# A change to a kernel

A Trainium2 kernel in Tile for eight cores. Each change is traced through the code before it is run; then its result is given, and at the end why.

## The inputs

From the reference program:

~~~python
D_MODEL = 1024
BATCH = 1
SEQ = 1024
DEPTH = 1
GRID_W = 64
CTX_LEN = 256
EPS = 1e-6
RG_WIDTH = D_MODEL
RG_BLOCKS = 16
RG_BLOCK = RG_WIDTH // RG_BLOCKS
RG_C = 8.0
CONV_W = 4
CONV_PAD_LEFT = 2
ML_WIDTH = D_MODEL
ML_HEADS = 4
ML_HEAD_DIM = ML_WIDTH // ML_HEADS
ML_QKV_BLOCK = 4
ML_CHUNK = 64
N_IN = 2 * RG_WIDTH + 2 * ML_WIDTH + 2 * D_MODEL
D_FF = int(math.ceil(8 * D_MODEL / 3 / 256)) * 256
kernel_name = "hybrid_rglru_mlstm_dit_block"
~~~

The reference program's inputs, by name, type and shape, before any split over the cores:

~~~text
x: bfloat16 [1, 1024, 1024]
c: bfloat16 [1, 1024]
ctx: bfloat16 [1, 256, 1024]
c_ctx: bfloat16 [1024]
w_mod: bfloat16 [1, 1024, 6144]
b_mod: bfloat16 [1, 6144]
norm1_g: bfloat16 [1, 1024]
norm2_g: bfloat16 [1, 1024]
w_in: bfloat16 [1, 1024, 6144]
rg_conv_w: bfloat16 [1, 4, 1024]
rg_conv_b: bfloat16 [1, 1024]
rg_wa: bfloat16 [1, 2, 16, 64, 64]
rg_ba: bfloat16 [1, 2, 1024]
rg_wx: bfloat16 [1, 2, 16, 64, 64]
rg_bx: bfloat16 [1, 2, 1024]
rg_lambda: bfloat16 [1, 2, 1024]
ml_conv_w: bfloat16 [1, 4, 1024]
ml_conv_b: bfloat16 [1, 1024]
ml_wq: bfloat16 [1, 256, 4, 4]
ml_wk: bfloat16 [1, 256, 4, 4]
ml_wv: bfloat16 [1, 256, 4, 4]
ml_wi: bfloat16 [1, 2, 3072, 4]
ml_bi: bfloat16 [1, 2, 4]
ml_wf: bfloat16 [1, 2, 3072, 4]
ml_bf: bfloat16 [1, 2, 4]
ml_norm_g: bfloat16 [1, 1024]
ml_skip: bfloat16 [1, 1024]
w_branch_rg: bfloat16 [1, 1024, 1024]
w_branch_ml: bfloat16 [1, 1024, 1024]
w_out: bfloat16 [1, 1024, 1024]
w_ffn_in: bfloat16 [1, 1024, 5632]
w_ffn_out: bfloat16 [1, 2816, 1024]
final_norm_g: bfloat16 [1024]
~~~

## The kernel

This version passes the check below. Parts that the changes do not touch are left out, as marked.

~~~python
from contextlib import ExitStack
import ml_dtypes
import numpy as np
import concourse.bass as bass
import concourse.tile as tile
from concourse import mybir
BF = mybir.dt.bfloat16
F32 = mybir.dt.float32
FR = mybir.dt.float32r
AF = mybir.ActivationFunctionType
ALU = mybir.AluOpType
AX = mybir.AxisListType
ET = mybir.EngineType
ALL = ("core_a", "core_b", "hbm")
PAIR = ("core_a", "core_b")
GROUP = [list(range(8))]
EPS = 1e-6
NEG = -1.0e30
NJ = 11
D_FF = 2816
def input_shard_spec():
    return {
        "w_mod": (None, None, ALL),
        "b_mod": (None, ALL),
        "rg_conv_w": (None, None, ALL),
        "rg_conv_b": (None, ALL),
        "rg_wa": (None, None, ALL, None, None),
        "rg_wx": (None, None, ALL, None, None),
        "rg_ba": (None, None, ALL),
        "rg_bx": (None, None, ALL),
        "rg_lambda": (None, None, ALL),
        "ml_bi": (None, "hbm", PAIR),
        "ml_bf": (None, "hbm", PAIR),
        "ml_norm_g": (None, ALL),
        "ml_skip": (None, ALL),
    }
def _consts():
# ... lines 38 to 41 left out
    for d in range(2):
        ok = (i[:, None] <= i[None, :]) if d == 0 else (i[:, None] >= i[None, :])
        f32[d, :, 0:128] = ok
        f32[d, 127 if d == 0 else 0, 128:256] = 1.0
        p = np.array([0, 1] + [2 + n for n in range(8)]) if d == 0 else np.array([1, 0] + [9 - n for n in range(8)])
        before = p[:, None] < p[None, :]
# ... lines 48 to 50 left out
        b16[d, :, 0:512] = np.tile(mst.T, (1, 4))
        b16[d, :, 512:1024] = np.tile(mst, (1, 4))
# ... lines 53 to 58 left out
def kernel(tc, ins, outs):
    nc = tc.nc
    V, S, P, T, Y = nc.vector, nc.scalar, nc.gpsimd, nc.tensor, nc.sync
    pid = nc.partition_id()
# ... lines 63 to 70 left out
    with es:
        ps = es.enter_context(tc.psum_pool(name="ps", bufs=8))
        K = es.enter_context(tc.sbuf_pool(name="keep", bufs=1))
        A = es.enter_context(tc.sbuf_pool(name="arena", bufs=1))
        def bank(dt=F32, shape=None):
            return ps.tile(shape or [128, 512], dt, name="bank", tag="bank")
        def at(kb, shape, dt, name, bufs=None):
            return A.tile(shape, dt, name=name, offset=int(kb * 1024), bufs=bufs)
        def exchange(dst, src, stream, **pat):
            with tc.collective(replica_groups=GROUP, shared_outs=[dst], sems=1, stream=stream) as cc:
                (r,) = cc.sems
                inc = cc.remote_dma_broadcast_einops(dst, src, remote_sem=r, **pat)
                cc.wait_inc(r, inc, acquire=[dst])
        hp = pid // 2
        x_t = at(12, [128, 1024], BF, "x_t")
        Y.dma_start(out=x_t[:], in_=ins["x"][0].rearrange("(r c) e -> c r e", c=64)[bass.ds(pid * 8, 8), :, :])
        cx_t = at(14, [32, 1024], BF, "cx_t")
        Y.dma_start(out=cx_t[:], in_=ins["ctx"][0, bass.ds(pid * 32, 32), :])
        cst = K.tile([128, 288], BF, name="cst")
        S.dma_start(out=cst[:], in_=t_cs[:, :])
        identb, onesb, bmask = cst[:, 0:128], cst[:, 128:256], cst[:, 256:288]
        va = K.tile([128, 128], BF, name="va")
        V.memset(va[:], 0.0)
        S.dma_start(out=va[0:8, :], in_=ins["c"][0].rearrange("(k p) -> k p", p=128))
        S.dma_start(out=va[8:16, :], in_=ins["c_ctx"][:].rearrange("(k p) -> k p", p=128))
        Y.dma_start(out=va[16:22, :], in_=ins["b_mod"][0].rearrange("(k p) -> k p", p=128))
        Y.dma_start(out=va[22:30, :], in_=ins["norm1_g"][0].rearrange("(k p) -> k p", p=128))
        wm = at(0, [128, 8, 768], BF, "wm")
        wmv = ins["w_mod"][0].rearrange("(k p) n -> p k n", p=128)
        for q in range(2):
            Y.dma_start(out=wm[:, 4 * q : 4 * q + 4], in_=wmv[:, 4 * q : 4 * q + 4])
        S.dma_start(out=va[30:38, :], in_=ins["norm2_g"][0].rearrange("(k p) -> k p", p=128))
        S.dma_start(out=va[38:46, :], in_=ins["final_norm_g"][:].rearrange("(k p) -> k p", p=128))
        identf = K.tile([128, 128], F32, name="identf")
        S.dma_start(out=identf[:], in_=t_ci[:, :])
        win = ins["w_in"][0].rearrange("(k p) n -> p k n", p=128)
        w1 = at(18, [128, 8, 256], BF, "w1")
        Y.dma_start(out=w1[:], in_=win[:, :, bass.ds(hp * 256 + 2048, 256)])
        w1r = at(22, [128, 8, 128], BF, "w1r")
        Y.dma_start(out=w1r[:], in_=win[:, :, bass.ds(pid * 128, 128)])
        vb = K.tile([128, 128], BF, name="vb")
        V.memset(vb[:], 0.0)
        for b in range(2):
            Y.dma_start(out=vb[4 + 4 * b : 8 + 4 * b, :], in_=ins["ml_conv_w"][0, :, bass.ds(hp * 256 + b * 128, 128)])
        Y.dma_start(out=vb[13:15, :], in_=ins["ml_conv_b"][0, bass.ds(hp * 256, 256)].rearrange("(b n) -> b n", b=2))
        Y.dma_start(out=vb[0:4, :], in_=ins["rg_conv_w"][0])
        Y.dma_start(out=vb[12:13, :], in_=ins["rg_conv_b"][:, :])
        Y.dma_start(out=vb[15:17, :], in_=ins["rg_ba"][0])
        Y.dma_start(out=vb[17:19, :], in_=ins["rg_bx"][0])
        Y.dma_start(out=vb[19:21, :], in_=ins["rg_lambda"][0])
        Y.dma_start(out=vb[21:22, :], in_=ins["ml_norm_g"][:, :])
        Y.dma_start(out=vb[22:23, :], in_=ins["ml_skip"][:, :])
        w4 = K.tile([128, 3, 2, 4], BF, name="w4")
        for q, nm in enumerate(("ml_wq", "ml_wk", "ml_wv")):
            for b in range(2):
                Y.dma_start(out=w4[:, q, b, :], in_=ins[nm][0, bass.ds(hp * 64 + b * 32, 32)].rearrange("n i o -> (n i) o"))
        wgt = K.tile([128, 2, 3, 2, 2, 4], BF, name="wgt")
        for g, nm in enumerate(("ml_wi", "ml_wf")):
            for q in range(3):
                for b in range(2):
                    Y.dma_start(
                        out=wgt[:, g, q, b, :, :],
                        in_=ins[nm][0, :, bass.ds(hp * 256 + b * 128 + q * 1024, 128), :].rearrange("d c h -> c d h"),
                    )
        gbias = K.tile([128, 2], BF, name="gbias")
        Y.dma_start(out=gbias[:, 0:1], in_=ins["ml_bi"][0, 0, :].partition_broadcast(128))
        Y.dma_start(out=gbias[:, 1:2], in_=ins["ml_bf"][0, 0, :].partition_broadcast(128))
        rgw = at(41, [128, 2, 2, 128], BF, "rgw")
        V.memset(rgw[:], 0.0)
        for g, nm in enumerate(("rg_wa", "rg_wx")):
            for b in range(2):
                Y.dma_start(
                    out=rgw[b * 64 : b * 64 + 64, :, g, b * 64 : b * 64 + 64],
                    in_=ins[nm][0, :, b].rearrange("d i o -> i d o"),
                )
        w2 = at(108, [128, 8, 4, 128], BF, "w2")
        for b, base in enumerate((1024, 3072, 4096, 5120)):
            Y.dma_start(out=w2[:, :, b, :], in_=win[:, :, bass.ds(pid * 128 + base, 128)])
        dcf = at(44, [128, 366], F32, "dcf")
        Y.dma_start(out=dcf[:], in_=t_cf[bass.ds(d * 128, 128), :])
        dcb = at(46, [128, 1024], BF, "dcb")
        Y.dma_start(out=dcb[:], in_=t_cb[bass.ds(d * 128, 128), :])
        epsf = K.tile([128, 1], F32, name="epsf")
        V.memset(epsf[:], EPS)
        onesf = K.tile([128, 128], F32, name="onesf")
        V.memset(onesf[:], 1.0)
        mine = K.tile([128, 8, 160], BF, name="mine")
        gat = at(88, [128, 2, 8, 4, 160], BF, "gat")
        for h in range(2):
            pt = bank(BF, [128, 4, 160])
            for k in range(4):
                kk = 4 * h + k
                T.transpose(pt[:, k, 0:128], x_t[:, kk * 128 : kk * 128 + 128], identb)
                T.transpose(pt[:, k, 128:160], cx_t[:, kk * 128 : kk * 128 + 128], identb[0:32, 0:32])
            V.tensor_copy(mine[:, 4 * h : 4 * h + 4, :], pt[:])
            exchange(
                gat[:, h].rearrange("p r k t -> p r (k t)"),
                mine[:, 4 * h : 4 * h + 4, :].rearrange("p k t -> p (k t)"),
                f"x{h}",
                repeat="R p f -> S p R f",
            )
        xT = mine[:, :, 0:128]
        pv = bank(BF, [128, 128])
        T.transpose(pv[:], va[:], identb)
        vA = K.tile([128, 128], F32, name="vA")
        V.tensor_copy(vA[:], pv[:])
        sil = K.tile([128, 8, 2], BF, name="sil")
        S.activation(sil[:].rearrange("p k c -> p c k"), vA[:, 0:16].rearrange("p (c k) -> p c k", c=2), AF.Silu)
        ss = K.tile([128, 2], F32, name="ss")
        V.memset(ss[:], 1.0)
        junk = at(26, [128, 1024], BF, "junk")
        S.activation(junk[:], x_t[:], AF.Square, accum_out=ss[:, 0:1])
        junk2 = at(28, [32, 1024], BF, "junk2")
        V.scalar_tensor_tensor(junk2[:], cx_t[:], 1.0, cx_t[:], op0=ALU.mult, op1=ALU.mult, accum_out=ss[0:32, 1:2])
        mmine = K.tile([128, 14], F32, name="mmine")
        rs = mmine[:, 12:14]
        S.activation(rs, ss[:], AF.Sqrt, scale=1.0 / 1024, bias=epsf[:])
        V.reciprocal(rs, rs)
        pm = bank()
        for j in range(6):
            for k in range(8):
                T.matmul(pm[:, 2 * j : 2 * j + 2], wm[:, k, j * 128 : (j + 1) * 128], sil[:, k, :], start=(k == 0), stop=(k == 7))
        V.tensor_tensor(
            mmine[:, 0:12].rearrange("p (j c) -> p j c", c=2),
            pm[:, 0:12].rearrange("p (j c) -> p j c", c=2),
            vA[:, 16:22].unsqueeze(2).to_broadcast([128, 6, 2]),
            op=ALU.add,
        )
        mall = K.tile([128, 8, 14], F32, name="mall")
        exchange(mall[:], mmine[:], "mods", repeat="R p f -> S p R f")
        pvb = bank(BF, [128, 128])
        T.transpose(pvb[:], vb[:], identb)
        vB = K.tile([128, 128], F32, name="vB")
        V.tensor_copy(vB[:], pvb[:])
        kap = K.tile([128, 2], F32, name="kap")
        S.activation(kap[:], vB[:, 19:21], AF.Exp, scale=-1.0)
        S.activation(kap[:], kap[:], AF.Ln, bias=1.0)
        nkap = K.tile([128, 2], F32, name="nkap")
        V.tensor_scalar(nkap[:], kap[:], -4.0, None, op0=ALU.mult)
        V.tensor_scalar(kap[:], kap[:], 4.0, None, op0=ALU.mult)
        hb = K.tile([128, 4], F32, name="hb")
        V.tensor_scalar(hb[:], vB[:, 15:19], 0.5, None, op0=ALU.mult)
        ngh = K.tile([128, 2], F32, name="ngh")
        V.tensor_scalar(ngh[:], vB[:, 21:23], 0.5, None, op0=ALU.mult)
        gbf = K.tile([128, 2], F32, name="gbf")
        V.tensor_copy(gbf[:], gbias[:])
        cdr = at(36, [128, 4, 128], BF, "cdr")
        cdm = at(32, [128, 2, 4, 128], FR, "cdm")
        for b in range(2):
            for j in range(4):
# ... lines 221 to 235 left out
        for q in range(3):
            for b in range(2):
                T.transpose(pbt[:, 2 * q + b, :], bd[q][b], identb)
        bdt = at(38.5, [128, 6, 128], BF, "bdt")
        V.tensor_copy(bdt[:], pbt[:])
        pqk = bank()
        for b in range(2):
            T.matmul(pqk[:, b * 128 : (b + 1) * 128], bdt[:, b, :], bdt[:, 2 + b, :], start=True, stop=True)
        mqk = at(40, [128, 2, 128], FR, "mqk")
        V.tensor_scalar(mqk[:], pqk[:, 0:256].rearrange("p (b n) -> p b n", b=2), 1.0 / 16, None, op0=ALU.mult)
        bdv = at(43, [128, 2, 128], FR, "bdv")
        for b in range(2):
            V.tensor_copy(bdv[:, b, :], bd[2][b])
        wgo = K.tile([128, 3, 2, 4, 2, 2], BF, name="wgo")
        for g in range(2):
            for b in range(2):
                for q in range(3):
                    V.tensor_scalar(
                        wgo[:, q, b, :, :, g],
                        wgt[:, g, q, b].rearrange("p d h -> p h d"),
                        1.0 / 32 if q == 1 else 0.5,
                        None,
                        op0=ALU.mult,
# ... lines 259 to 261 left out
        for b in range(2):
            T.matmul(pg[:, 32 * b : 32 * b + 16], bdt[:, b, :], wgf[:, 0, b, :], start=True, stop=False)
            T.matmul(pg[:, 32 * b : 32 * b + 16], bdt[:, 2 + b, :], wgf[:, 1, b, :], start=False, stop=True)
            T.matmul(pg[:, 32 * b + 16 : 32 * b + 32], bdt[:, 4 + b, :], wgf[:, 2, b, :], start=True, stop=True)
        gxu = K.tile([128, 64], FR, name="gxu")
        V.tensor_copy(gxu[:], pg[:, 0:64])
        gat32 = at(48, [128, 8, 1280], FR, "gat32")
        for k in range(8):
            (V.tensor_copy if k % 2 else S.copy)(gat32[:, k, 0:1024].rearrange("p (r t) -> p r t", r=8), gat[:, k // 4, :, k % 4, 0:128])
            (V.tensor_copy if k % 2 else S.copy)(gat32[:, k, 1024:1280].rearrange("p (r t) -> p r t", r=8), gat[:, k // 4, :, k % 4, 128:160])
        mvt = K.tile([128, 8, 12], F32, name="mvt")
        V.tensor_copy(mvt[:], mall[:, :, 0:12])
        mv = mvt[:].rearrange("p r (i c) -> p (r i) c", c=2)
        g1n, g2n, gfn = vA[:, 22:30], vA[:, 30:38], vA[:, 38:46]
        s1 = K.tile([128, 8, 2], F32, name="s1")
        for c in range(2):
            V.scalar_tensor_tensor(s1[:, :, c], mv[:, 8:16, c], 1.0, g1n, op0=ALU.add, op1=ALU.mult)
        shb = K.tile([128, 8, 2], BF, name="shb")
        V.tensor_copy(shb[:], mv[:, 0:8, :])
        wl = at(116, [128, 8, 256], FR, "wl")
        wc = at(124, [128, 8, 256], FR, "wc")
        wlr = at(132, [128, 8, 128], BF, "wlr")
        wcr = at(134, [128, 8, 128], BF, "wcr")
        for k in range(8):
            V.tensor_scalar(wl[:, k], w1[:, k], s1[:, k, 0:1], None, op0=ALU.mult)
            S.activation(wc[:, k], w1[:, k], AF.Copy, scale=s1[:, k, 1:2])
        for k in range(8):
            P.tensor_scalar(wlr[:, k], w1r[:, k], s1[:, k, 0:1], None, op0=ALU.mult)
            P.tensor_scalar(wcr[:, k], w1r[:, k], s1[:, k, 1:2], None, op0=ALU.mult)
        s2 = K.tile([128, 8], F32, name="s2")
        V.scalar_tensor_tensor(s2[:], mv[:, 32:40, 0], 1.0, g2n, op0=ALU.add, op1=ALU.mult)
        gate1h = K.tile([128, 8], F32, name="gate1h")
        V.tensor_scalar(gate1h[:], mv[:, 16:24, 0], 0.5, None, op0=ALU.mult)
        sh2, gate2 = mv[:, 24:32, 0], mv[:, 40:48, 0]
        rsb = at(183.5, [128, 1280], F32, "rsb")
        ub = at(136, [128, 2, 1288], FR, "ub")
        rb = at(188.5, [128, 1288], BF, "rb")
        z8 = K.tile([128, 8], F32, name="z8")
        P.memset(z8[:], 0.0)
        for t in (ub[:, 0], ub[:, 1], rb[:]):
            P.tensor_copy(t[:, 0:2], z8[:, 0:2])
            P.tensor_copy(t[:, 1026:1029], z8[:, 0:3])
            P.tensor_copy(t[:, 1285:1288], z8[:, 0:3])
        def evac(o, hh):
            n = 256 if hh == 2 else 512
            t = at(191.25, [128, 512], F32, "ev", bufs=2)
            V.tensor_tensor(t[:, 0:n], o[:, 0:n], rsb[:, 512 * hh : 512 * hh + n], op=ALU.mult)
            return t[:, 0:n]
        def proj(b, hh):
            n = 256 if hh == 2 else 512
            o = bank()
            for k in range(8):
                if b < 2:
                    T.matmul(o[:, 0:n], (wc if hh == 2 else wl)[:, k, b * 128 : b * 128 + 128], gat32[:, k, 512 * hh : 512 * hh + n], start=(k == 0), stop=(k == 7))
                else:
                    rhs = gat[:, k // 4, :, k % 4, 128:160] if hh == 2 else gat[:, k // 4, 4 * hh : 4 * hh + 4, k % 4, 0:128]
                    T.matmul(o[:, 0:n], (wcr if hh == 2 else wlr)[:, k, :], rhs, start=(k == 0), stop=(k == 7))
            return o
        def proj_out(o, b, hh):
            t = evac(o, hh)
            bi = bias[:, b, (1 if hh == 2 else 0) : (2 if hh == 2 else 1)]
            if hh == 2:
                dst = ub[:, b, 1029:1285] if b < 2 else rb[:, 1029:1285]
                S.activation(dst, t, AF.Identity, bias=bi)
            elif b < 2:
                S.activation(ub[:, b, 2 + 512 * hh : 2 + 512 * hh + 512], t, AF.Identity, bias=bi)
            else:
                dst = rb[:, 2:1026].rearrange("p (r c) -> p c r", c=64)[:, 32 * hh : 32 * hh + 32, :]
                S.activation(dst, t.rearrange("p (c r) -> p c r", r=16), AF.Identity, bias=bi)
        for h in range(2):
            o = bank()
            for r_ in range(4):
                T.matmul(o[:, r_ * 128 : (r_ + 1) * 128], mall[:, 4 * h + r_, 12:13].to_broadcast([128, 128]), identf[:], start=True, stop=True)
            V.tensor_copy(rsb[:, 512 * h : 512 * h + 512], o[:])
        o = bank()
        for r_ in range(8):
            T.matmul(o[:, r_ * 32 : (r_ + 1) * 32], mall[0:32, r_, 13:14].to_broadcast([32, 128]), identf[0:32, 0:32], start=True, stop=True)
        V.tensor_copy(rsb[:, 1024:1280], o[:, 0:256])
        pb = bank()
        for b in range(3):
            for k in range(8):
                wsrc = w1[:, k, b * 128 : b * 128 + 128] if b < 2 else w1r[:, k, :]
                T.matmul(pb[:, 2 * b : 2 * b + 2], wsrc, shb[:, k, :], start=(k == 0), stop=(k == 7))
        bias = K.tile([128, 3, 2], F32, name="bias")
        V.tensor_copy(bias[:], pb[:, 0:6].rearrange("p (j c) -> p j c", c=2))
        def mat(kb, nm, name):
            t = at(kb, [128, 8, 1024], BF, name)
            for h in range(4):
                Y.dma_start(out=t[:, 2 * h : 2 * h + 2], in_=ins[nm][0].rearrange("(k p) n -> p k n", p=128)[:, 2 * h : 2 * h + 2])
            return t
        fsrc = ins["w_ffn_in"][0].rearrange("(k p) n -> p k n", p=128)
        fofs = [88, 96, 104, 48, 56, 64, 72, 80, 120, 128, 0]
        wfi = {}
        def ffn_in(j):
            t = at(fofs[j], [128, 8, 2, 256], BF, f"wfi{j}")
            for g in range(2):
                Y.dma_start(out=t[:, :, g, :], in_=fsrc[:, :, g * D_FF + 256 * j : g * D_FF + 256 * j + 256])
            wfi[j] = t
        gofs = [8, 16, 24, 32, 40, 112]
        wfo = {}
        def ffn_out(j):
            n = 4 if j < 5 else 2
            t = at(gofs[j], [128, n, 1024], BF, f"wfo{j}")
            for a in range(0, n, 2):
                r0 = 512 * j + 128 * a
                Y.dma_start(out=t[:, a : a + 2, :], in_=ins["w_ffn_out"][0, r0 : r0 + 256, :].rearrange("(a p) n -> p a n", p=128))
            wfo[j] = t
        wbr = mat(0, "w_branch_rg", "wbr")
        wbm = mat(16, "w_branch_ml", "wbm")
        for b in range(2):
            for hh in (0, 1, 2):
                proj_out(proj(b, hh), b, hh)
        def conv(buf, i, seg):
            o = bank()
            base, n = (1027, 256) if seg == 2 else (512 * seg, 512)
            for j in range(4):
                T.matmul(o[:, 0:n], cdr[:, j, :] if i == 0 else cdm[:, i - 1, j, :], buf[:, base + j : base + j + n], start=(j == 0), stop=(j == 3))
            return o, n
        segpos = {0: 256, 1: 768, 2: 0}
        xc = at(146.25, [128, 2, 1280], FR, "xc")
        xcb = at(156.25, [128, 2, 1280], BF, "xcb")
        def mlconv(b):
            for seg in (0, 1, 2):
                o, n = conv(ub[:, b], 1 + b, seg)
                p0 = segpos[seg]
                S.activation(xc[:, b, p0 : p0 + n], o[:, 0:n], AF.Silu, bias=mlcb[:, b : b + 1])
                P.tensor_copy(xcb[:, b, p0 : p0 + n], xc[:, b, p0 : p0 + n])
        mlconv(0)
        proj_out(proj(2, 0), 2, 0)
        mlconv(1)
        for hh in (1, 2):
            proj_out(proj(2, hh), 2, hh)
        pgt = bank()
        for c in range(10):
            u0 = 1029 + 128 * c if c < 2 else 2 + 128 * (c - 2)
            for b in range(2):
                T.matmul(pgt[:, c * 16 : c * 16 + 16], xc[:, b, c * 128 : (c + 1) * 128], gxu[:, 32 * b : 32 * b + 16], start=(b == 0), stop=False)
                T.matmul(pgt[:, c * 16 : c * 16 + 16], ub[:, b, u0 : u0 + 128], gxu[:, 32 * b + 16 : 32 * b + 32], start=False, stop=(b == 1))
        gpm = K.tile([128, 8, 10, 2], F32, name="gpm")
        V.tensor_copy(gpm[:], pgt[:, 0:160].rearrange("p (c s g) -> p s c g", s=8, g=2))
        gpa = K.tile([128, 8, 20], F32, name="gpa")
        exchange(gpa[:], gpm[:].rearrange("p s c g -> p s (c g)"), "gates", rearrange="R p S f -> S p R f")
        pb = bank()
        for b in range(4):
            for k in range(8):
                T.matmul(pb[:, 2 * b : 2 * b + 2], w2[:, k, b, :], shb[:, k, :], start=(k == 0), stop=(k == 7))
        bias2 = K.tile([128, 4], F32, name="bias2")
        V.tensor_copy(bias2[:], pb[:, 0:8:2])
        halfb = K.tile([128, 4], F32, name="halfb")
        V.tensor_scalar(halfb[:], bias2[:], 0.5, None, op0=ALU.mult)
        w2s = w2
        for k in range(8):
            P.tensor_scalar(w2s[:, k], w2[:, k], s1[:, k, 0:1], None, op0=ALU.mult)
        big = at(48, [128, 8, 1280], F32, "big")
        xr = big[:, 6, :]
        xrb = at(188.5, [128, 1280], BF, "xrb")
        for seg in (2, 0, 1):
            o, n = conv(rb[:], 0, seg)
            p0 = segpos[seg]
            S.activation(xr[:, p0 : p0 + n], o[:, 0:n], AF.Identity, bias=rgcb)
        P.tensor_copy(xrb[:], xr)
        qt = at(161.25, [128, 2, 1024], FR, "qt")
        for b in range(2):
            for hh in range(2):
# ... lines 426 to 447 left out
        hdd = [big[:, 7, :], big[:, 0, :]]
        def rg_tanh(dd):
            for g in range(2):
                for p0, n in ((0, 256), (256, 512), (768, 512)):
                    o = bank()
                    T.matmul(o[:, 0:n], rgw[:, dd, g, :], xrb[:, p0 : p0 + n], start=True, stop=True)
                    S.activation(th[dd][:, g, p0 : p0 + n], o[:, 0:n], AF.Tanh, scale=0.5, bias=hb[:, 2 * g + dd : 2 * g + dd + 1])
        def rg1(dd):
            thr, thi = th[dd][:, 0, :], th[dd][:, 1, :]
            S.activation(ta, thr, AF.Tanh, scale=kap[:, dd : dd + 1], bias=kap[:, dd : dd + 1])
            S.activation(aa, thr, AF.Exp, scale=nkap[:, dd : dd + 1], bias=nkap[:, dd : dd + 1])
            P.tensor_tensor(thr, aa, aa, op=ALU.mult)
        def rg2(dd):
            thr, thi = th[dd][:, 0, :], th[dd][:, 1, :]
            V.scalar_tensor_tensor(thr, thr, 1.0, ta, op0=ALU.add, op1=ALU.mult)
            S.activation(ta, thr, AF.Sqrt, scale=0.25)
            V.scalar_tensor_tensor(thi, thi, 1.0, xr, op0=ALU.add, op1=ALU.mult)
            P.tensor_tensor(thi, thi, ta, op=ALU.mult)
        def rg3(dd):
            thi, hd = th[dd][:, 1, :], hdd[dd]
            if dd == 0:
                V.tensor_tensor_scan(hd, aa, thi, 0.0, op0=ALU.mult, op1=ALU.add)
            else:
                V.tensor_tensor_scan(hd[:, 255::-1], aa[:, 255::-1], thi[:, 255::-1], 0.0, op0=ALU.mult, op1=ALU.add)
                V.tensor_tensor_scan(hd[:, 1279:255:-1], aa[:, 1279:255:-1], thi[:, 1279:255:-1], hd[:, 0:1], op0=ALU.mult, op1=ALU.add)
        rg_tanh(0)
        rg_tanh(1)
# ... lines 475 to 478 left out
        def lat_proj(b, hh):
            o = bank()
            for k in range(8):
                T.matmul(o[:], w2s[:, k, b, :], gat[:, k // 4, 4 * hh : 4 * hh + 4, k % 4, 0:128], start=(k == 0), stop=(k == 7))
            return evac(o, hh)
        bun = at(136, [128, 8, 5, 128], BF, "bun")
        def fill_thm(hh):
            S.activation(thm[:, 512 * hh : 512 * hh + 512], lat_proj(1, hh), AF.Tanh, scale=0.5, bias=halfb[:, 1:2])
        def fill_g(g, hh):
            o = lat_proj(2 + g, hh)
            S.activation(bun[:, 4 * hh : 4 * hh + 4, 2 + g, :], o.rearrange("p (s t) -> p s t", s=4), AF.Tanh, scale=0.5, bias=halfb[:, 2 + g : 3 + g])
        def fill_gel(hh):
            S.activation(gel[:, 512 * hh : 512 * hh + 512], lat_proj(0, hh), AF.Gelu_apprx_tanh, bias=bias2[:, 0:1])
        fill_thm(0)
# ... lines 493 to 496 left out
        gs = K.tile([128, 20], F32, name="gs")
        V.tensor_reduce(gs[:], gpa[:].rearrange("p r f -> p f r"), axis=AX.X, op=ALU.add)
        gv = gs[:].rearrange("p (c g) -> p c g", g=2)
        li = K.tile([128, 10], F32, name="li")
        V.tensor_scalar(li[:], gv[:, :, 0], gbf[:, 0:1], None, op0=ALU.add)
        fx = K.tile([128, 10], F32, name="fx")
        V.tensor_scalar(fx[:], gv[:, :, 1], gbf[:, 1:2], None, op0=ALU.add)
        sp = K.tile([128, 10], F32, name="sp")
# ... lines 505 to 507 left out
        lf = K.tile([128, 10], F32, name="lf")
# ... lines 509 to 511 left out
        totb = K.tile([10, 128], F32, name="totb")
# ... lines 513 to 517 left out
        Bc = K.tile([128, 10], F32, name="Bc")
        V.tensor_copy(Bc[:], o2[:, 0:10])
        Gc = K.tile([128, 10], F32, name="Gc")
        V.tensor_tensor(Gc[:], li[:], Bc[:], op=ALU.subtract)
        Ml = K.tile([128, 10], F32, name="Ml")
# ... lines 523 to 533 left out
        Mend = K.tile([128, 10], F32, name="Mend")
        V.tensor_copy(Mend[:], o[:, 0:10])
        mx = K.tile([128, 10, 10], F32, name="mx")
        V.tensor_tensor(mx[:], pbm, Mend[:].unsqueeze(1).to_broadcast([128, 10, 10]), op=ALU.add)
        Mp = K.tile([128, 10], F32, name="Mp")
        V.tensor_reduce(Mp[:], mx[:], axis=AX.X, op=ALU.max)
        V.tensor_scalar(Mp[:], Mp[:], 0.0, None, op0=ALU.max)
        Mi = K.tile([128, 10], F32, name="Mi")
        V.tensor_tensor(Mi[:], Mp[:], Mend[:], op=ALU.max)
        Mt = K.tile([128, 10], F32, name="Mt")
        V.tensor_tensor(Mt[:], Mp[:], Ml[:], op=ALU.max)
        nMt = K.tile([128, 10], F32, name="nMt")
        V.tensor_scalar(nMt[:], Mt[:], -1.0, None, op0=ALU.mult)
        D = K.tile([128, 4, 10], F32, name="D")
# ... lines 548 to 555 left out
        W = at(124, [128, 8, 128], BF, "W")
        PT = W
        for hh in range(2):
# ... lines 559 to 563 left out
        for hh in range(2):
# ... lines 565 to 590 left out
        for i in range(10):
# ... lines 592 to 601 left out
            if i >= 2:
# ... lines 603 to 607 left out
                dn = K.tile([128, 1], F32, name="dn", bufs=2)
# ... lines 609 to 620 left out
        H = at(116, [128, 8, 256], BF, "H")
# ... lines 622 to 751 left out
~~~

## The check

Each version is built for the chip and then run in the instruction-level simulator with its race detector on. The run must end, and the outputs must be finite and agree with the reference within bounds. A version can fail by a data race, a semaphore race, a deadlock, NaN or inf, wrong values, a read of memory that it has not written, or a refusal by the build. The simulator fills memory that was never written with NaN and refuses most reads of bytes that still belong to an earlier tile. Tile gives a tile its slot at its first write; tiles of one tag take their slots in the order in which the code first writes them, while other ready work may be reordered; a deadlock over slots is found when the kernel is built. The race detector takes semaphore waits and drains, with what follows from them, as order. Queue order serves between TensorE's matmuls and transposes, except in the row-tile case below; on another engine it does not order a compute instruction's write after an earlier compute instruction's read, whatever the distance. It also counts as data races, when nothing orders them, two engines on one PSUM bank and 32-partition quadrant, reads included; two matmuls from different row tiles of one tiling mode into one bank and quadrant; and two Pool instructions in which different Q7 cores both read or both write the same 16 partitions, the cores being counted from each operand's start partition. A wait on an engine's compute instruction covers its earlier compute instructions. Most reads of SBUF or PSUM bytes last written under another tensor's name are refused, padding included.

## Change 1, to the kernel above

~~~diff
--- before.py
+++ after.py
@@ -20,8 +20,6 @@
 D_FF = 2816
 def input_shard_spec():
     return {
-        "w_mod": (None, None, ALL),
-        "b_mod": (None, ALL),
         "rg_conv_w": (None, None, ALL),
         "rg_conv_b": (None, ALL),
         "rg_wa": (None, None, ALL, None, None),
@@ -82,9 +80,10 @@
                 inc = cc.remote_dma_broadcast_einops(dst, src, remote_sem=r, **pat)
                 cc.wait_inc(r, inc, acquire=[dst])
         hp = pid // 2
-        x_t = at(12, [128, 1024], BF, "x_t")
-        Y.dma_start(out=x_t[:], in_=ins["x"][0].rearrange("(r c) e -> c r e", c=64)[bass.ds(pid * 8, 8), :, :])
-        cx_t = at(14, [32, 1024], BF, "cx_t")
+        x_t = K.tile([128, 1024], BF, name="x_t")
+        xv = ins["x"][0].rearrange("(r c) e -> c r e", c=64)
+        Y.dma_start(out=x_t[:], in_=xv[bass.ds(pid * 8, 8), :, :])
+        cx_t = at(22, [32, 1024], BF, "cx_t")
         Y.dma_start(out=cx_t[:], in_=ins["ctx"][0, bass.ds(pid * 32, 32), :])
         cst = K.tile([128, 288], BF, name="cst")
         S.dma_start(out=cst[:], in_=t_cs[:, :])
@@ -93,26 +92,27 @@
         V.memset(va[:], 0.0)
         S.dma_start(out=va[0:8, :], in_=ins["c"][0].rearrange("(k p) -> k p", p=128))
         S.dma_start(out=va[8:16, :], in_=ins["c_ctx"][:].rearrange("(k p) -> k p", p=128))
-        Y.dma_start(out=va[16:22, :], in_=ins["b_mod"][0].rearrange("(k p) -> k p", p=128))
-        Y.dma_start(out=va[22:30, :], in_=ins["norm1_g"][0].rearrange("(k p) -> k p", p=128))
-        wm = at(0, [128, 8, 768], BF, "wm")
+        wmA = at(24, [128, 8, 256], BF, "wmA")
         wmv = ins["w_mod"][0].rearrange("(k p) n -> p k n", p=128)
-        for q in range(2):
-            Y.dma_start(out=wm[:, 4 * q : 4 * q + 4], in_=wmv[:, 4 * q : 4 * q + 4])
-        S.dma_start(out=va[30:38, :], in_=ins["norm2_g"][0].rearrange("(k p) -> k p", p=128))
-        S.dma_start(out=va[38:46, :], in_=ins["final_norm_g"][:].rearrange("(k p) -> k p", p=128))
+        Y.dma_start(out=wmA[:], in_=wmv[:, :, bass.ds(pid * 256, 256)])
+        S.dma_start(out=va[16:18, :], in_=ins["b_mod"][0, bass.ds(pid * 256, 256)].rearrange("(k p) -> k p", p=128))
+        S.dma_start(out=va[22:30, :], in_=ins["norm1_g"][0].rearrange("(k p) -> k p", p=128))
         identf = K.tile([128, 128], F32, name="identf")
         S.dma_start(out=identf[:], in_=t_ci[:, :])
+        xa = at(0, [128, 10, 1024], BF, "xa")
         win = ins["w_in"][0].rearrange("(k p) n -> p k n", p=128)
-        w1 = at(18, [128, 8, 256], BF, "w1")
-        Y.dma_start(out=w1[:], in_=win[:, :, bass.ds(hp * 256 + 2048, 256)])
-        w1r = at(22, [128, 8, 128], BF, "w1r")
+        w1 = at(28, [128, 8, 256], BF, "w1")
+        for s in range(10):
+            if s == 4:
+                Y.dma_start(out=w1[:], in_=win[:, :, bass.ds(hp * 256 + 2048, 256)])
+            Y.dma_start(out=xa[:, s, :], in_=xv[8 * s : 8 * s + 8, :, :] if s < 8 else ins["ctx"][0, 128 * (s - 8) : 128 * (s - 7), :])
+        w1r = at(156.25, [128, 8, 128], BF, "w1r")
         Y.dma_start(out=w1r[:], in_=win[:, :, bass.ds(pid * 128, 128)])
         vb = K.tile([128, 128], BF, name="vb")
         V.memset(vb[:], 0.0)
         for b in range(2):
-            Y.dma_start(out=vb[4 + 4 * b : 8 + 4 * b, :], in_=ins["ml_conv_w"][0, :, bass.ds(hp * 256 + b * 128, 128)])
-        Y.dma_start(out=vb[13:15, :], in_=ins["ml_conv_b"][0, bass.ds(hp * 256, 256)].rearrange("(b n) -> b n", b=2))
+            S.dma_start(out=vb[4 + 4 * b : 8 + 4 * b, :], in_=ins["ml_conv_w"][0, :, bass.ds(hp * 256 + b * 128, 128)])
+        S.dma_start(out=vb[13:15, :], in_=ins["ml_conv_b"][0, bass.ds(hp * 256, 256)].rearrange("(b n) -> b n", b=2))
         Y.dma_start(out=vb[0:4, :], in_=ins["rg_conv_w"][0])
         Y.dma_start(out=vb[12:13, :], in_=ins["rg_conv_b"][:, :])
         Y.dma_start(out=vb[15:17, :], in_=ins["rg_ba"][0])
@@ -122,15 +122,14 @@
         Y.dma_start(out=vb[22:23, :], in_=ins["ml_skip"][:, :])
         w4 = K.tile([128, 3, 2, 4], BF, name="w4")
         for q, nm in enumerate(("ml_wq", "ml_wk", "ml_wv")):
-            for b in range(2):
-                Y.dma_start(out=w4[:, q, b, :], in_=ins[nm][0, bass.ds(hp * 64 + b * 32, 32)].rearrange("n i o -> (n i) o"))
-        wgt = K.tile([128, 2, 3, 2, 2, 4], BF, name="wgt")
+            Y.dma_start(out=w4[:, q], in_=ins[nm][0, bass.ds(hp * 64, 64)].rearrange("(b n) i o -> (n i) b o", b=2))
+        wgt = K.tile([128, 2, 2, 3, 2, 4], BF, name="wgt")
         for g, nm in enumerate(("ml_wi", "ml_wf")):
-            for q in range(3):
+            for q in range(2):
                 for b in range(2):
                     Y.dma_start(
-                        out=wgt[:, g, q, b, :, :],
-                        in_=ins[nm][0, :, bass.ds(hp * 256 + b * 128 + q * 1024, 128), :].rearrange("d c h -> c d h"),
+                        out=wgt[:, g, q, :, b],
+                        in_=ins[nm][0, q].rearrange("(q r) h -> r q h", q=3)[bass.ds(hp * 256 + 128 * b, 128)],
                     )
         gbias = K.tile([128, 2], BF, name="gbias")
         Y.dma_start(out=gbias[:, 0:1], in_=ins["ml_bi"][0, 0, :].partition_broadcast(128))
@@ -143,6 +142,11 @@
                     out=rgw[b * 64 : b * 64 + 64, :, g, b * 64 : b * 64 + 64],
                     in_=ins[nm][0, :, b].rearrange("d i o -> i d o"),
                 )
+        Y.dma_start(out=va[18:22, :], in_=ins["b_mod"][0, bass.ds(pid * 512 + 2048, 512)].rearrange("(k p) -> k p", p=128))
+        Y.dma_start(out=va[30:38, :], in_=ins["norm2_g"][0].rearrange("(k p) -> k p", p=128))
+        Y.dma_start(out=va[38:46, :], in_=ins["final_norm_g"][:].rearrange("(k p) -> k p", p=128))
+        wmB = at(146.25, [128, 8, 512], BF, "wmB")
+        Y.dma_start(out=wmB[:], in_=wmv[:, :, bass.ds(pid * 512 + 2048, 512)])
         w2 = at(108, [128, 8, 4, 128], BF, "w2")
         for b, base in enumerate((1024, 3072, 4096, 5120)):
             Y.dma_start(out=w2[:, :, b, :], in_=win[:, :, bass.ds(pid * 128 + base, 128)])
@@ -154,50 +158,43 @@
         V.memset(epsf[:], EPS)
         onesf = K.tile([128, 128], F32, name="onesf")
         V.memset(onesf[:], 1.0)
-        mine = K.tile([128, 8, 160], BF, name="mine")
-        gat = at(88, [128, 2, 8, 4, 160], BF, "gat")
-        for h in range(2):
-            pt = bank(BF, [128, 4, 160])
-            for k in range(4):
-                kk = 4 * h + k
-                T.transpose(pt[:, k, 0:128], x_t[:, kk * 128 : kk * 128 + 128], identb)
-                T.transpose(pt[:, k, 128:160], cx_t[:, kk * 128 : kk * 128 + 128], identb[0:32, 0:32])
-            V.tensor_copy(mine[:, 4 * h : 4 * h + 4, :], pt[:])
-            exchange(
-                gat[:, h].rearrange("p r k t -> p r (k t)"),
-                mine[:, 4 * h : 4 * h + 4, :].rearrange("p k t -> p (k t)"),
-                f"x{h}",
-                repeat="R p f -> S p R f",
-            )
-        xT = mine[:, :, 0:128]
         pv = bank(BF, [128, 128])
-        T.transpose(pv[:], va[:], identb)
+        T.transpose(pv[0:128, 0:30], va[0:30, :], identb[0:30, 0:30])
         vA = K.tile([128, 128], F32, name="vA")
-        V.tensor_copy(vA[:], pv[:])
+        V.tensor_copy(vA[:, 0:30], pv[:, 0:30])
         sil = K.tile([128, 8, 2], BF, name="sil")
         S.activation(sil[:].rearrange("p k c -> p c k"), vA[:, 0:16].rearrange("p (c k) -> p c k", c=2), AF.Silu)
         ss = K.tile([128, 2], F32, name="ss")
         V.memset(ss[:], 1.0)
-        junk = at(26, [128, 1024], BF, "junk")
+        junk = at(173.25, [128, 1024], BF, "junk")
         S.activation(junk[:], x_t[:], AF.Square, accum_out=ss[:, 0:1])
-        junk2 = at(28, [32, 1024], BF, "junk2")
+        junk2 = at(175.25, [32, 1024], BF, "junk2")
         V.scalar_tensor_tensor(junk2[:], cx_t[:], 1.0, cx_t[:], op0=ALU.mult, op1=ALU.mult, accum_out=ss[0:32, 1:2])
-        mmine = K.tile([128, 14], F32, name="mmine")
-        rs = mmine[:, 12:14]
+        mmine = K.tile([128, 6], F32, name="mmine")
+        rs = mmine[:, 4:6]
         S.activation(rs, ss[:], AF.Sqrt, scale=1.0 / 1024, bias=epsf[:])
         V.reciprocal(rs, rs)
-        pm = bank()
-        for j in range(6):
+        def mods(wt, nj, dst, brow):
+            pm = bank()
+            for j in range(nj):
+                for k in range(8):
+                    T.matmul(pm[:, 2 * j : 2 * j + 2], wt[:, k, j * 128 : (j + 1) * 128], sil[:, k, :], start=(k == 0), stop=(k == 7))
+            V.tensor_tensor(
+                dst.rearrange("p (j c) -> p j c", c=2),
+                pm[:, 0 : 2 * nj].rearrange("p (j c) -> p j c", c=2),
+                vA[:, brow : brow + nj].unsqueeze(2).to_broadcast([128, nj, 2]),
+                op=ALU.add,
+            )
+        mods(wmA, 2, mmine[:, 0:4], 16)
+        mall = K.tile([128, 8, 6], F32, name="mall")
+        exchange(mall[:], mmine[:], "mods", repeat="R p f -> S p R f")
+        gat32 = at(48, [128, 8, 1280], FR, "gat32")
+        gat = at(88, [128, 8, 1280], BF, "gat")
+        for s in range(10):
+            pt = bank(BF, [128, 8, 128])
             for k in range(8):
-                T.matmul(pm[:, 2 * j : 2 * j + 2], wm[:, k, j * 128 : (j + 1) * 128], sil[:, k, :], start=(k == 0), stop=(k == 7))
-        V.tensor_tensor(
-            mmine[:, 0:12].rearrange("p (j c) -> p j c", c=2),
-            pm[:, 0:12].rearrange("p (j c) -> p j c", c=2),
-            vA[:, 16:22].unsqueeze(2).to_broadcast([128, 6, 2]),
-            op=ALU.add,
-        )
-        mall = K.tile([128, 8, 14], F32, name="mall")
-        exchange(mall[:], mmine[:], "mods", repeat="R p f -> S p R f")
+                T.transpose(pt[:, k, :], xa[:, s, k * 128 : k * 128 + 128], identb)
+            (V.tensor_copy if s % 2 else S.copy)(gat32[:, :, 128 * s : 128 * s + 128], pt[:])
         pvb = bank(BF, [128, 128])
         T.transpose(pvb[:], vb[:], identb)
         vB = K.tile([128, 128], F32, name="vB")
@@ -252,7 +249,7 @@
                 for q in range(3):
                     V.tensor_scalar(
                         wgo[:, q, b, :, :, g],
-                        wgt[:, g, q, b].rearrange("p d h -> p h d"),
+                        wgt[:, g, :, q, b].rearrange("p d h -> p h d"),
                         1.0 / 32 if q == 1 else 0.5,
                         None,
                         op0=ALU.mult,
@@ -265,12 +262,8 @@
             T.matmul(pg[:, 32 * b + 16 : 32 * b + 32], bdt[:, 4 + b, :], wgf[:, 2, b, :], start=True, stop=True)
         gxu = K.tile([128, 64], FR, name="gxu")
         V.tensor_copy(gxu[:], pg[:, 0:64])
-        gat32 = at(48, [128, 8, 1280], FR, "gat32")
-        for k in range(8):
-            (V.tensor_copy if k % 2 else S.copy)(gat32[:, k, 0:1024].rearrange("p (r t) -> p r t", r=8), gat[:, k // 4, :, k % 4, 0:128])
-            (V.tensor_copy if k % 2 else S.copy)(gat32[:, k, 1024:1280].rearrange("p (r t) -> p r t", r=8), gat[:, k // 4, :, k % 4, 128:160])
-        mvt = K.tile([128, 8, 12], F32, name="mvt")
-        V.tensor_copy(mvt[:], mall[:, :, 0:12])
+        mvt = K.tile([128, 8, 4], F32, name="mvt")
+        V.tensor_copy(mvt[:], mall[:, :, 0:4])
         mv = mvt[:].rearrange("p r (i c) -> p (r i) c", c=2)
         g1n, g2n, gfn = vA[:, 22:30], vA[:, 30:38], vA[:, 38:46]
         s1 = K.tile([128, 8, 2], F32, name="s1")
@@ -278,21 +271,14 @@
             V.scalar_tensor_tensor(s1[:, :, c], mv[:, 8:16, c], 1.0, g1n, op0=ALU.add, op1=ALU.mult)
         shb = K.tile([128, 8, 2], BF, name="shb")
         V.tensor_copy(shb[:], mv[:, 0:8, :])
-        wl = at(116, [128, 8, 256], FR, "wl")
-        wc = at(124, [128, 8, 256], FR, "wc")
-        wlr = at(132, [128, 8, 128], BF, "wlr")
-        wcr = at(134, [128, 8, 128], BF, "wcr")
+        wl = at(116, [128, 8, 384], FR, "wl")
+        wc = at(161.25, [128, 8, 384], FR, "wc")
         for k in range(8):
-            V.tensor_scalar(wl[:, k], w1[:, k], s1[:, k, 0:1], None, op0=ALU.mult)
-            S.activation(wc[:, k], w1[:, k], AF.Copy, scale=s1[:, k, 1:2])
+            V.tensor_scalar(wl[:, k, 0:256], w1[:, k], s1[:, k, 0:1], None, op0=ALU.mult)
+            S.activation(wc[:, k, 0:256], w1[:, k], AF.Copy, scale=s1[:, k, 1:2])
         for k in range(8):
-            P.tensor_scalar(wlr[:, k], w1r[:, k], s1[:, k, 0:1], None, op0=ALU.mult)
-            P.tensor_scalar(wcr[:, k], w1r[:, k], s1[:, k, 1:2], None, op0=ALU.mult)
-        s2 = K.tile([128, 8], F32, name="s2")
-        V.scalar_tensor_tensor(s2[:], mv[:, 32:40, 0], 1.0, g2n, op0=ALU.add, op1=ALU.mult)
-        gate1h = K.tile([128, 8], F32, name="gate1h")
-        V.tensor_scalar(gate1h[:], mv[:, 16:24, 0], 0.5, None, op0=ALU.mult)
-        sh2, gate2 = mv[:, 24:32, 0], mv[:, 40:48, 0]
+            P.tensor_scalar(wl[:, k, 256:384], w1r[:, k], s1[:, k, 0:1], None, op0=ALU.mult)
+            P.tensor_scalar(wc[:, k, 256:384], w1r[:, k], s1[:, k, 1:2], None, op0=ALU.mult)
         rsb = at(183.5, [128, 1280], F32, "rsb")
         ub = at(136, [128, 2, 1288], FR, "ub")
         rb = at(188.5, [128, 1288], BF, "rb")
@@ -311,11 +297,7 @@
             n = 256 if hh == 2 else 512
             o = bank()
             for k in range(8):
-                if b < 2:
-                    T.matmul(o[:, 0:n], (wc if hh == 2 else wl)[:, k, b * 128 : b * 128 + 128], gat32[:, k, 512 * hh : 512 * hh + n], start=(k == 0), stop=(k == 7))
-                else:
-                    rhs = gat[:, k // 4, :, k % 4, 128:160] if hh == 2 else gat[:, k // 4, 4 * hh : 4 * hh + 4, k % 4, 0:128]
-                    T.matmul(o[:, 0:n], (wcr if hh == 2 else wlr)[:, k, :], rhs, start=(k == 0), stop=(k == 7))
+                T.matmul(o[:, 0:n], (wc if hh == 2 else wl)[:, k, b * 128 : b * 128 + 128], gat32[:, k, 512 * hh : 512 * hh + n], start=(k == 0), stop=(k == 7))
             return o
         def proj_out(o, b, hh):
             t = evac(o, hh)
@@ -331,11 +313,11 @@
         for h in range(2):
             o = bank()
             for r_ in range(4):
-                T.matmul(o[:, r_ * 128 : (r_ + 1) * 128], mall[:, 4 * h + r_, 12:13].to_broadcast([128, 128]), identf[:], start=True, stop=True)
+                T.matmul(o[:, r_ * 128 : (r_ + 1) * 128], mall[:, 4 * h + r_, 4:5].to_broadcast([128, 128]), identf[:], start=True, stop=True)
             V.tensor_copy(rsb[:, 512 * h : 512 * h + 512], o[:])
         o = bank()
         for r_ in range(8):
-            T.matmul(o[:, r_ * 32 : (r_ + 1) * 32], mall[0:32, r_, 13:14].to_broadcast([32, 128]), identf[0:32, 0:32], start=True, stop=True)
+            T.matmul(o[:, r_ * 32 : (r_ + 1) * 32], mall[0:32, r_, 5:6].to_broadcast([32, 128]), identf[0:32, 0:32], start=True, stop=True)
         V.tensor_copy(rsb[:, 1024:1280], o[:, 0:256])
         pb = bank()
         for b in range(3):
@@ -344,10 +326,18 @@
                 T.matmul(pb[:, 2 * b : 2 * b + 2], wsrc, shb[:, k, :], start=(k == 0), stop=(k == 7))
         bias = K.tile([128, 3, 2], F32, name="bias")
         V.tensor_copy(bias[:], pb[:, 0:6].rearrange("p (j c) -> p j c", c=2))
+        sent = []
+        def bulk(out, in_):
+            t = Y.dma_start(out=out, in_=in_)
+            if len(sent) > 1:
+                tc.add_manual_dep(
+                    t.ins, sent[-2].ins.name, mybir.DependencyInfo(mybir.DependencyClass.Sync, mybir.DependencyReason.DATA), reason="at most two bulk pieces in flight"
+                )
+            sent.append(t)
         def mat(kb, nm, name):
             t = at(kb, [128, 8, 1024], BF, name)
             for h in range(4):
-                Y.dma_start(out=t[:, 2 * h : 2 * h + 2], in_=ins[nm][0].rearrange("(k p) n -> p k n", p=128)[:, 2 * h : 2 * h + 2])
+                bulk(t[:, 2 * h : 2 * h + 2], ins[nm][0].rearrange("(k p) n -> p k n", p=128)[:, 2 * h : 2 * h + 2])
             return t
         fsrc = ins["w_ffn_in"][0].rearrange("(k p) n -> p k n", p=128)
         fofs = [88, 96, 104, 48, 56, 64, 72, 80, 120, 128, 0]
@@ -355,7 +345,7 @@
         def ffn_in(j):
             t = at(fofs[j], [128, 8, 2, 256], BF, f"wfi{j}")
             for g in range(2):
-                Y.dma_start(out=t[:, :, g, :], in_=fsrc[:, :, g * D_FF + 256 * j : g * D_FF + 256 * j + 256])
+                bulk(t[:, :, g, :], fsrc[:, :, g * D_FF + 256 * j : g * D_FF + 256 * j + 256])
             wfi[j] = t
         gofs = [8, 16, 24, 32, 40, 112]
         wfo = {}
@@ -364,13 +354,33 @@
             t = at(gofs[j], [128, n, 1024], BF, f"wfo{j}")
             for a in range(0, n, 2):
                 r0 = 512 * j + 128 * a
-                Y.dma_start(out=t[:, a : a + 2, :], in_=ins["w_ffn_out"][0, r0 : r0 + 256, :].rearrange("(a p) n -> p a n", p=128))
+                bulk(t[:, a : a + 2, :], ins["w_ffn_out"][0, r0 : r0 + 256, :].rearrange("(a p) n -> p a n", p=128))
             wfo[j] = t
         wbr = mat(0, "w_branch_rg", "wbr")
         wbm = mat(16, "w_branch_ml", "wbm")
-        for b in range(2):
-            for hh in (0, 1, 2):
-                proj_out(proj(b, hh), b, hh)
+        for hh, b in ((0, 0), (0, 1), (1, 0), (2, 0), (1, 1), (2, 1)):
+            proj_out(proj(b, hh), b, hh)
+        for k in range(8):
+            P.tensor_copy(gat[:, k, :], gat32[:, k, :])
+        pvl = bank(BF, [128, 128])
+        T.transpose(pvl[:], va[:], identb)
+        V.tensor_copy(vA[:, 30:46], pvl[:, 30:46])
+        V.tensor_copy(vA[:, 18:22], pvl[:, 18:22])
+        mmB = K.tile([128, 8], F32, name="mmB")
+        mods(wmB, 4, mmB[:], 18)
+        mallB = K.tile([128, 8, 8], F32, name="mallB")
+        exchange(mallB[:], mmB[:], "modsB", repeat="R p f -> S p R f")
+        mvB = mallB[:].rearrange("p r (i c) -> p (r i) c", c=2)
+        s2 = K.tile([128, 8], F32, name="s2")
+        V.scalar_tensor_tensor(s2[:], mvB[:, 16:24, 0], 1.0, g2n, op0=ALU.add, op1=ALU.mult)
+        gate1h = K.tile([128, 8], F32, name="gate1h")
+        V.tensor_scalar(gate1h[:], mvB[:, 0:8, 0], 0.5, None, op0=ALU.mult)
+        sh2, gate2 = mvB[:, 8:16, 0], mvB[:, 24:32, 0]
+        px = bank(BF, [128, 8, 128])
+        xT = K.tile([128, 8, 128], BF, name="xT")
+        for k in range(8):
+            T.transpose(px[:, k, :], x_t[:, k * 128 : (k + 1) * 128], identb)
+        V.tensor_copy(xT[:], px[:])
         def conv(buf, i, seg):
             o = bank()
             base, n = (1027, 256) if seg == 2 else (512 * seg, 512)
@@ -381,7 +391,7 @@
         xc = at(146.25, [128, 2, 1280], FR, "xc")
         xcb = at(156.25, [128, 2, 1280], BF, "xcb")
         def mlconv(b):
-            for seg in (0, 1, 2):
+            for seg in (2, 0, 1):
                 o, n = conv(ub[:, b], 1 + b, seg)
                 p0 = segpos[seg]
                 S.activation(xc[:, b, p0 : p0 + n], o[:, 0:n], AF.Silu, bias=mlcb[:, b : b + 1])
@@ -479,7 +489,7 @@
         def lat_proj(b, hh):
             o = bank()
             for k in range(8):
-                T.matmul(o[:], w2s[:, k, b, :], gat[:, k // 4, 4 * hh : 4 * hh + 4, k % 4, 0:128], start=(k == 0), stop=(k == 7))
+                T.matmul(o[:], w2s[:, k, b, :], gat[:, k, 512 * hh : 512 * hh + 512], start=(k == 0), stop=(k == 7))
             return evac(o, hh)
         bun = at(136, [128, 8, 5, 128], BF, "bun")
         def fill_thm(hh):
~~~

### Trace

1. Hunks, in order.
 - Shard spec: `w_mod`, `b_mod` become whole on each core.
 - `x_t` goes to pool K; `cx_t` to 22 KiB; new `wmA` (24), `xa` (0), `w1` (28), `w1r` (156.25); some loads go to the S queue.
 - `w4`, `wgt`: fewer, wider DMAs; `wgt` axes become g, d, q, b, h.
 - Late `va` rows, new `wmB` (146.25).
 - `mine` and two exchanges removed; short `va` transpose; `mods()`; `mmine`/`mall` 6 wide; `gat32` filled from `xa` through banks.
 - `wl`, `wc` 384 wide (116, 161.25); `wlr`, `wcr` gone; `proj` uses one path.
 - `bulk` adds manual dependencies.
 - Projection order; Pool fills `gat`; second `va` transpose; `mmB`, `mallB`, "modsB"; `xT` from `px`.
 - `mlconv` segment order; `lat_proj` indices.

2. Modulation columns. `wmA` holds columns 256·pid to 256·pid+255. In `mallB`'s counterpart `mvt`, `"p r (i c) -> p (r i) c"` with i=2 gives chunk 2r+i: core 0 chunks 0,1; core 4 chunks 8,9; core 7 chunks 14,15. So `mv[:, 0:8]` is shift and `mv[:, 8:16]` scale, as before. `wmB` starts at 512·pid+2048; core 7 ends at 3584+2048+512 = 6144 = 6·1024, in bounds. `mvB` index 4r+i is old chunk 16+4r+i: old 16:24 becomes 0:8 (gate1), 24:32 becomes 8:16 (sh2), 32:40 becomes 16:24 (s2), 40:48 becomes 24:32 (gate2). The diff uses exactly these.

3. Does the short transpose read unwritten rows? `T.transpose(pv[0:128, 0:30], va[0:30, :], identb[0:30, 0:30])` reads rows 0–29. `V.memset(va[:], 0.0)` writes all rows, and DMAs for 0:8, 8:16, 16:18, 22:30 and also 18:22 stand above it, so all are traced as its producers. The output is 30 two-byte elements; the Trainium skill's PSUM page says a 2-byte transpose writes pairs, and 30 is even from an aligned start, so each lands in place. The copy takes only `pv[:, 0:30]`. Columns 30:46 of `vA` come from `pvl`, written before `s2` reads `g2n`; `g1n` is 22:30, already present. The rewrite of 18:22 stores the same values. No printed line reads `vA` past 46.

4. `mods` shapes: nj=2 gives `pm[:, 0:4]` and `mmine[:, 0:4]`; nj=4 gives `pm[:, 0:8]` and `mmB[:]` of 8. Each j's group finishes its 8 matmuls before the next j starts, so a later start flag, which clears bits and not data, harms no open group. `rs = mmine[:, 4:6]` is fully written: `ss` is memset to 1, then accumulated. The rsb matmuls read `mall` columns 4 and 5, matching.

5. Tokens. `xa[:, s, :]` takes `xv[8s:8s+8]`, the same AP as core s's `x_t`: s=0 columns 0–7, s=7 columns 56–63; s=8 and 9 take ctx rows 0–127 and 128–255. `gat32[:, :, 128 * s : 128 * s + 128]` therefore has the former order, the latter 256 columns being ctx. `pt` is 8·128·2 = 2048 bytes, one bank, and is read only after its eight transposes. The S and V halves (even and odd s) use different pt tiles, hence different banks while live, so no bank is shared by two engines without a dependency. The s=9 copy ends at column 1280.

6. Arena intervals in KiB: `xa` 0–20, `cx_t` 22–24, `wmA` 24–28, `w1` 28–32, `cdm` 32–36. `wbr` (0–16) and `wbm` (16–32) come after the last reads of all of these: the transposes, `junk2`, `mods(wmA…)`, and the `pb` bias matmuls. `wl` 116–128 lies after `w2` (108–116). `ub` 136–146.0625, `wmB` 146.25–154.25, `w1r` 156.25–158.25, `wc` 161.25–173.25, `junk` 173.25, `junk2` 175.25–177.25, `rsb` 183.5. Disjoint.
 - `xc` (146.25–156.25) replaces `wmB`: first written in `mlconv(0)`, after `mods(wmB, …)` in the code.
 - `xcb` (156.25) replaces `w1r`, last read by the `pb` matmuls and Pool scalings above it.
 - `qt` (161.25) replaces `wc`; `proj(2, 2)`, its last reader, stands earlier. `big` replaces `gat32` after the same projection and the Pool copies.
 Could a slot cycle arise? Every successor's first write follows the predecessor's last read in code, so each wait points backward. The placement of `bd` (lines 221–235) is unprinted.

7. Space in K. Growth: `x_t` +2048, `xT` +2048, `mine` −2560, `mmine` 64→32, `mall` 448→192, `mvt` 384→128, `mmB` +32, `mallB` +256; net 1280 bytes per partition. The printed arena ends at 191.25 KiB + 4 KiB = 199936 bytes. Printed K tiles after the change, padded to 32 bytes: constants and vectors through `vB` 3520; `kap` to `gbf` 160; `wgo`, `gxu`, `s1`, `shb`, `z8`, `bias` 608; `gpm`, `gpa` 1280; `bias2`, `halfb` 64; gate-scan tiles, `totb`, `mx`, `D`, `dn` about 2016; `x_t`, `xT` 4096; remaining new small ones 704. Sum about 12448, total about 212384 against about 212,800 (about 208 KiB). A few hundred bytes remain, but K tiles in the left-out lines count too. The sum cannot be formed; the risk stays open, and nothing printed exceeds the limit.

8. `wgt`: `ins[nm][0, q]` with q in 0..1 is direction q, [3072, 4]; `"(q r) h -> r q h"` gives [1024, 3, 4], sliced to [128, 3, 4]; the target `wgt[:, g, q, :, b]` is [128, 3, 4]. The reader `wgt[:, g, :, q, b]` is [128, 2, 4] → h d. Correct. `w4`: block index hp·64 + 32b + n, as before; n stride 16 and i stride 4 merge.

9. `wl`, `wc` third block: Pool writes `wl[:, k, 256:384]` in SBUF as FR, before `proj(2, …)`. All operands start at partition 0, so the Q7 cores keep their own partitions. `b * 128` for b=2 reaches 256:384. Both matmul operands are FR.

10. `bulk`: with pieces 0,1 free, piece 2 depends on piece 0, piece 3 on 1, the last on the one two before. If the edge means the new instruction waits for the named one, all edges point backward and no cycle forms, also with the slot waits. The call has an instruction and a name, the shape of "this one depends on that name". It only adds order, so no race comes of it.

11. `gat`: Pool writes `gat[:, k, :]` for all 8 k from a complete `gat32`; `lat_proj` reads `gat[:, k, 512 * hh : …]`, at most column 1023. `xT` has the former shape [128, 8, 128], now as a tile; its readers are left out. `x_t` in K stays intact until `px`, which fills one bank.

12. Exchanges: streams "mods", "modsB", "gates" are distinct, each with its own semaphore from `cc.sems` and an acquire on its destination. `mallB` is read only after its block. `mall` and `mallB` are whole after eight sources, R = 8. The order is the same on all cores. The removed "x0" and "x1" leave no waiter, as their waits were inside `exchange`.

13. `mlconv` order 2, 0, 1: segment 2 writes p0=0, segments 0 and 1 write 256 and 768; all 1280 columns covered, and `ub` is complete from the six projections (0,0) to (2,1) over hh, b.

14. No certain fault found. The riskiest new access is the reuse of 146.25 KiB by `xc` over `wmB`, closed by `mods(wmB, 4, mmB[:], 18)` standing before `mlconv(0)`. What remains open is the narrow K total, which would be a refusal at the build. The forecast is a pass.

Verdict before the run: it passes the check (chance of passing: 73 in 100).

### Result

The version passed the check.

## Why change 1 passed

A near version deadlocked:

~~~text
concourse.bass_interp.DeadlockException: Deadlock detected!
Tile wfi0_1360 (needed by I-1361, InstDMACopy from kernel.py::330) is waiting for a slot of tag 'offset=90112 bytes=8192 bufs=1 align_bytes=32' of pool 'arena' (bufs=1); live tiles on the bytes of that tag's free slots: gat_229.
Tile xc_600 (needed by I-607, InstActivation from kernel.py::377) is waiting for a slot of tag 'offset=149760 bytes=10240 bufs=1 align_bytes=32' of pool 'arena' (bufs=1); live tiles on the bytes of that tag's free slots: wmB_174.
If tiles on the same bytes must be live at the same time, give one of them other bytes, for example with offset= or a larger ring window.
[cut]
~~~

From that version to this one (the hunks that bear on the fault; one other is left out):

~~~diff
--- before.py
+++ after.py
@@ -362,4 +363,23 @@
         for k in range(8):
             P.tensor_copy(gat[:, k, :], gat32[:, k, :])
+        pvl = bank(BF, [128, 128])
+        T.transpose(pvl[:], va[:], identb)
+        V.tensor_copy(vA[:, 30:46], pvl[:, 30:46])
+        V.tensor_copy(vA[:, 18:22], pvl[:, 18:22])
+        mmB = K.tile([128, 8], F32, name="mmB")
+        mods(wmB, 4, mmB[:], 18)
+        mallB = K.tile([128, 8, 8], F32, name="mallB")
+        exchange(mallB[:], mmB[:], "modsB", repeat="R p f -> S p R f")
+        mvB = mallB[:].rearrange("p r (i c) -> p (r i) c", c=2)
+        s2 = K.tile([128, 8], F32, name="s2")
+        V.scalar_tensor_tensor(s2[:], mvB[:, 16:24, 0], 1.0, g2n, op0=ALU.add, op1=ALU.mult)
+        gate1h = K.tile([128, 8], F32, name="gate1h")
+        V.tensor_scalar(gate1h[:], mvB[:, 0:8, 0], 0.5, None, op0=ALU.mult)
+        sh2, gate2 = mvB[:, 8:16, 0], mvB[:, 24:32, 0]
+        px = bank(BF, [128, 8, 128])
+        xT = K.tile([128, 8, 128], BF, name="xT")
+        for k in range(8):
+            T.transpose(px[:, k, :], x_t[:, k * 128 : (k + 1) * 128], identb)
+        V.tensor_copy(xT[:], px[:])
         def conv(buf, i, seg):
             o = bank()
@@ -392,23 +412,4 @@
         gpa = K.tile([128, 8, 20], F32, name="gpa")
         exchange(gpa[:], gpm[:].rearrange("p s c g -> p s (c g)"), "gates", rearrange="R p S f -> S p R f")
-        pvl = bank(BF, [128, 128])
-        T.transpose(pvl[:], va[:], identb)
-        V.tensor_copy(vA[:, 30:46], pvl[:, 30:46])
-        V.tensor_copy(vA[:, 18:22], pvl[:, 18:22])
-        mmB = K.tile([128, 8], F32, name="mmB")
-        mods(wmB, 4, mmB[:], 18)
-        mallB = K.tile([128, 8, 8], F32, name="mallB")
-        exchange(mallB[:], mmB[:], "modsB", repeat="R p f -> S p R f")
-        mvB = mallB[:].rearrange("p r (i c) -> p (r i) c", c=2)
-        s2 = K.tile([128, 8], F32, name="s2")
-        V.scalar_tensor_tensor(s2[:], mvB[:, 16:24, 0], 1.0, g2n, op0=ALU.add, op1=ALU.mult)
-        gate1h = K.tile([128, 8], F32, name="gate1h")
-        V.tensor_scalar(gate1h[:], mvB[:, 0:8, 0], 0.5, None, op0=ALU.mult)
-        sh2, gate2 = mvB[:, 8:16, 0], mvB[:, 24:32, 0]
-        px = bank(BF, [128, 8, 128])
-        xT = K.tile([128, 8, 128], BF, name="xT")
-        for k in range(8):
-            T.transpose(px[:, k, :], x_t[:, k * 128 : (k + 1) * 128], identb)
-        V.tensor_copy(xT[:], px[:])
         pb = bank()
         for b in range(4):
~~~

The place most likely to break is the arena reuse at 146.25 KiB. `wmB = at(146.25, [128, 8, 512], BF, "wmB")` and `xc = at(146.25, [128, 2, 1280], FR, "xc")` share bytes, and `xc` gets its slot only after the last reader of `wmB`. The line that keeps it right is `mods(wmB, 4, mmB[:], 18)`, written before `mlconv(0)`.

In the near version the block holding that call stood after the "gates" exchange. That exchange sends `gpm`, which comes from `pgt`, whose matmuls read `xc`. The `pvl` and `mods` results come from `bank()`, tag "bank", and banks are first written in code order. So the banks of `mods(wmB, …)` came behind the bank of `pgt`, whose first write reads `xc`, and `xc` needed `wmB` released. The message says it: `xc_600` waits, and the live tile on its bytes is `wmB_174` (offset 149760 = 146.25·1024). The message names only the slot; the link through the banks follows from the code order of the tag "bank". The `wfi0_1360` line, waiting on `gat_229`, is likely a consequence: `gat`'s readers come later in the stalled work.

The rule, slot at first write and one tag in code order, comes from the stated check; the blocking pair from the message.

On a chip. No chip run of this version is shown, and a pass in the simulator leaves that open.

The trace in hindsight. The forecast was right. Step 6 decided it, with the line named in step 14: readers of `wmB` stand before the first write of `xc`. Step 6 did not name the bank ring that would link the two. Step 6 is false for `cdm` in "come after the last reads of all of these": `conv` reads `cdm` after `wbr` and `wbm` are loaded, which is harmless because its bytes, 32 to 36 KiB, are not theirs. Step 7's sums hold for the printed tiles, and it left open the K tiles in the left-out lines; the pass settles that all of them fit. Step 10's reading of the edge direction was a guess; the pass shows no cycle there.

To carry over. When a change puts a new tile on bytes that a later tile reuses, check that the earlier tile's last reader stands in the code before the later tile's first write, counting the waits that a shared PSUM tag adds in code order.
